# A change to a kernel

A Trainium2 kernel in Tile. Each change is traced through the code before it is run; then its result is given, and at the end why.

## The inputs

From the reference program:

~~~python
D_MODEL = 2048
BATCH = 1
SEQ = 256
DEPTH = 2
CHUNK = 64
N_MIXERS = 2
N_A = (DEPTH + N_MIXERS - 1) // N_MIXERS
N_B = DEPTH // N_MIXERS
NORM_EPS = 1e-6
SGU_BLOCK = 128
SGU_WIDTH = 2 * D_MODEL
SGU_GROUPS = 16
SGU_GROUP_DIM = SGU_WIDTH // SGU_GROUPS
MLA_HEADS = 16
Q_LORA_RANK = 448
KV_LORA_RANK = 512
QK_NOPE_DIM = 128
QK_ROPE_DIM = 64
V_HEAD_DIM = 128
MLA_WIDTH = MLA_HEADS * V_HEAD_DIM
ROPE_THETA = 10000.0
Q_BLOCK = 128
N_MIXERS_2 = 3
HEAD_DIM = 64
ROPE_DIM = HEAD_DIM // 4
ROPE_THETA_2 = 500000.0
NORM_EPS_2 = 1e-5
A_HEADS = D_MODEL // HEAD_DIM
A_KV_HEADS = A_HEADS // 8
A_GROUP = A_HEADS // A_KV_HEADS
A_WIDTH = A_HEADS * HEAD_DIM
A_KV_WIDTH = A_KV_HEADS * HEAD_DIM
A_IN = 2 * A_WIDTH + 2 * A_KV_WIDTH
A_WINDOW = 128
A_QBLOCK = 128
B_HEADS = D_MODEL // HEAD_DIM
B_KV_GROUPS = 4
B_GROUP = B_HEADS // B_KV_GROUPS
B_WIDTH = B_HEADS * HEAD_DIM
B_KV_WIDTH = B_KV_GROUPS * HEAD_DIM
B_N_BRANCH = 3
CMP_BLOCK = 32
CMP_STRIDE = 16
SLC_BLOCK = 64
def setup_inputs(seed=0):
    out = dict(first_inputs(seed))
    for name, value in second_inputs(seed + 1).items():
        if name != "x":
            out[name + "_2"] = value
    return out
def setup_inputs(seed=0):
    import zlib
    import numpy as np
    out = dict(_drawn_inputs(seed))
    spreads = {}
    factors = {'ada_b': 2.928,
     'sgu_norm_g': 5.804,
     'sgu_b_s': 4.799,
     'mla_q_norm_g': 8.0,
     'mla_kv_norm_g': 3.65,
     'norm_w_2': 8.0,
     'final_norm_w_2': 7.806,
     'a_sinks_2': 4.903,
     'b_cmp_k_pos_2': 8.0,
     'b_cmp_v_pos_2': 16.032}
    for name, (base, spread) in spreads.items():
        noise = np.random.default_rng([zlib.crc32(name.encode()), seed]).standard_normal(out[name].shape)
        drawn = base * np.exp(spread * noise) if base else spread * noise
        out[name] = __import__('jax').numpy.asarray(drawn.astype(out[name].dtype))
    for name, factor in factors.items():
        out[name] = (out[name] * factor).astype(out[name].dtype)
    return out
~~~

## The kernel

This version passes the check below. Parts that the changes do not touch are left out, as marked.

~~~python
from contextlib import ExitStack
import numpy as np
import concourse.bass as bass
import concourse.tile as tile
from concourse import mybir
F32 = mybir.dt.float32
F32R = mybir.dt.float32r
AF = mybir.ActivationFunctionType
ALU = mybir.AluOpType
AX = mybir.AxisListType.X
PSUM = bass.MemoryType.PSUM
P = 128
T = 256
# ... lines 14 to 16 left out
CST_COLS = {}
def _constants():
    parts = []
    col = 0
    def add(name, a):
        nonlocal col
        CST_COLS[name] = (col, col + a.shape[1])
        col += a.shape[1]
        parts.append(a.astype(np.float32))
    q = np.arange(P)[:, None]
    k = np.arange(P)[None, :]
    zero = np.zeros((P, P), np.float32)
    caus = np.where(k <= q, 0.0, NEG)
    add("ident", np.eye(P))
    add("band", np.where(k > q, 0.0, NEG))
    add("caus", caus)
    add("zero", zero)
    add("caus2", caus)
# ... lines 35 to 43 stand in the diff
    add("hsel", (np.arange(P)[:, None] // 16 == np.arange(8)[None, :]).astype(np.float32))
    inv2 = (np.float32(500000.0) ** (-np.arange(0, 16, 2, dtype=np.float32) / np.float32(16))).astype(np.float32)
    add("inv2", np.broadcast_to(inv2, (P, 8)))
    return np.ascontiguousarray(np.concatenate(parts, axis=1))
CST = _constants()
class Kern:
    def __init__(self, ctx, tc, aps):
# ... lines 51 to 55 left out
        self.wr = e(tc.tile_pool(name="wraw", bufs=3))
        self.wh = e(tc.tile_pool(name="whi", bufs=4))
        self.wl = e(tc.tile_pool(name="wlo", bufs=4))
        self.bp = e(tc.tile_pool(name="blk", bufs=28))
# ... lines 60 to 62 left out
        self.pa = e(tc.tile_pool(name="acc", bufs=3, space=PSUM))
        self.dp = e(tc.tile_pool(name="dram", bufs=1, space=bass.MemoryType.DRAM))
        self.last_w = None
        self.side, self.rate, self.due, self.mod, self.gp = [], 0.0, 0.0, {}, []
        self.px = e(tc.tile_pool(name="aux", bufs=5, space=PSUM))
    def blk(self, shape, dt=F32, name="b"):
        return self.bp.tile(shape, dt, tag="blk", name=name)
    def prob(self, name="p"):
        return self.pp.tile([P, 384], F32, tag="p", name=name)
    def acc(self, shape=None, name="acc"):
        return self.pa.tile(shape or [P, 512], F32, tag="acc", name=name)
    def aux(self, shape=None, name="aux"):
        return self.px.tile(shape or [P, 512], F32, tag="aux", name=name)
    def tiny(self, shape, name):
        return self.tp.tile(shape, F32, tag=name, name=name)
    def sm(self, shape, name):
        return self.sp.tile(shape, F32, tag=name, name=name)
    def setup(self):
        nc, cp, a = self.nc, self.cp, self.aps
        self.cst = cp.tile([P, CST.shape[1]], F32, name="cst")
        nc.scalar.dma_start(out=self.cst[:, 0:P], in_=a["cst"][:, 0:P])
        C = lambda n: self.cst[:, CST_COLS[n][0]:CST_COLS[n][1]]
        self.C = C
        self.ident = C("ident")
# ... lines 87 to 90 left out
        def ld(dst, src):
            nc.scalar.dma_start(out=dst, in_=src)
# ... lines 93 to 106 left out
        ps = self.aux()
        nc.tensor.transpose(ps[:, 0:104], r1[0:104, :], self.ident[0:104, 0:104])
        nc.tensor.transpose(ps[:, 104:200], r2[0:96, :], self.ident[0:96, 0:96])
# ... lines 110 to 116 left out
        self.kpos = cc[:, 104:120]
        self.vpos = cc[:, 120:136]
# ... lines 119 to 127 left out
        for j in range(4):
            self.w_dma(self.x[j], self.x_src(j))
    def w_dma(self, dst, src):
        prev = self.last_w
        if prev is None:
            self.last_w = self.nc.sync.dma_start(out=dst, in_=src)
        else:
            with self.tc.issue_after(prev.ins):
                self.last_w = self.nc.sync.dma_start(out=dst, in_=src)
    def x_src(self, j):
        return self.xd[:, j * 512:(j + 1) * 512].rearrange("(t p) n -> p t n", p=P)
    def reload_x(self, j):
        b = self.blk([P, 2, 512], F32, "xr")
        self.w_dma(b, self.x_src(j))
# ... lines 142 to 146 left out
    def hi_lo(self, hi, lo, src):
        self.nc.scalar.activation(hi, src, AF.Copy)
        self.nc.vector.tensor_tensor(lo, src, hi.bitcast(F32), op=ALU.subtract)
    def split_w(self, raw, p, kt, n):
        nc = self.nc
        parts = []
        m = kt // 2
        for b in range(2):
            s = raw[0:p, b * m * n:(b + 1) * m * n]
            hi = self.wh.tile([P, 1024], F32R, tag="h", name="whi")[0:p, 0:m * n]
            lo = self.wl.tile([P, 1024], F32R, tag="l", name="wlo")[0:p, 0:m * n]
            self.hi_lo(hi, lo, s)
            parts.append([x.rearrange("p (k n) -> p k n", k=m) for x in (hi, lo)])
        return lambda k: (parts[k // m][0][:, k % m, :], parts[k // m][1][:, k % m, :])
    def load_w(self, src):
        p, kt, n = src.shape
        raw = self.wr.tile([P, 2048], F32, tag="w", name="wraw")
        self.w_dma(raw[0:p, 0:kt * n].rearrange("p (k n) -> p k n", k=kt), src)
        return self.split_w(raw, p, kt, n)
    def mm3(self, out, lh, ll, rh, rl, start, stop):
        mm = self.nc.tensor.matmul
# ... lines 168 to 181 stand in the diff
        self.due += self.rate
        while self.due >= 1.0 and self.side:
            self.due -= 1.0
            if next(self.side[0], None) is None:
                self.side.pop(0)
        if not self.side:
            self.due = 0.0
# ... lines 189 to 194 left out
    def project(self, xT, w, c0, n, groups=None, ps=None, last=True):
        groups = range(len(xT)) if groups is None else groups
        first = ps is None
        ps = ps or [self.acc(name=f"acc{t}") for t in range(2)]
        for i, g in enumerate(groups):
            wt = self.load_w(self.wsrc(w, 4 * g, c0, n))
            self.xs_tile(ps, xT, 4 * g, wt, 4, n, first and i == 0, last and i == len(groups) - 1)
            self.tick()
        return ps
    def out_chunks(self, yT, w):
        for j in range(4):
            yield j, self.project(yT, w, j * 512, 512)
# ... lines 207 to 211 left out
    def rstd(self, out, ss, dim, eps):
        nc = self.nc
        n = ss.shape[1]
        nc.gpsimd.tensor_scalar(out, ss, 1.0 / dim, eps, op0=ALU.mult, op1=ALU.add)
        nc.gpsimd.tensor_tensor(out, out, self.mhalf[:, 0:n], op=ALU.pow)
    def sumsq(self, src, out):
        junk = self.sp.tile([P, 512], mybir.dt.bfloat16, tag="junk", name="junk")
        self.nc.scalar.activation(junk[:, 0:src.shape[1]], src, AF.Square, accum_out=out)
    def make_hT(self, src, gain, shift=None):
        return [self.hT_group(g, src, gain, shift) for g in range(KT // 4)]
    def hT_group(self, g, src, gain, shift=None):
        nc = self.nc
        if True:
            hi = self.blk([P, 4, T], F32R, "hT_hi")
            lo = self.blk([P, 4, T], F32R, "hT_lo")
            for h in range(2):
                ps = self.aux([P, 2, T])
                for kk in range(2):
                    for t in range(2):
                        nc.tensor.transpose(ps[:, kk, t * P:(t + 1) * P], src(t, 4 * g + 2 * h + kk), self.ident)
                if shift is not None:
                    tmp = self.blk([P, 2, T], F32, "hTt")
                for kk in range(2):
                    k = 4 * g + 2 * h + kk
                    gc = gain[:, k:k + 1]
                    if shift is None:
                        nc.scalar.activation(hi[:, 2 * h + kk, :], ps[:, kk, :], AF.Copy, scale=gc)
                        nc.vector.scalar_tensor_tensor(
                            lo[:, 2 * h + kk, :], ps[:, kk, :], gc, hi[:, 2 * h + kk, :].bitcast(F32),
                            op0=ALU.mult, op1=ALU.subtract)
                    else:
                        nc.vector.tensor_scalar(tmp[:, kk, :], ps[:, kk, :], gc, shift[:, k:k + 1],
                                                op0=ALU.mult, op1=ALU.add)
                if shift is not None:
                    self.hi_lo(hi[:, 2 * h:2 * h + 2, :], lo[:, 2 * h:2 * h + 2, :], tmp)
            return hi, lo
    def ada_acc(self, i, cols):
        nc, a = self.nc, self.aps
        acc = self.blk([P, 2, 512], F32, "adacc")
        for k2 in range(8):
            w = self.wr.tile([P, 2048], F32, tag="w", name="adaw")
            wv = w.rearrange("p (k s n) -> p k s n", k=2, s=2)
            for s, c0 in enumerate(cols):
                self.w_dma(wv[:, :, s, :], a["ada_w"][i, k2 * 256:(k2 + 1) * 256, c0:c0 + 512].rearrange(
                    "(k p) n -> p k n", p=P))
            for k in range(2):
                kk = 2 * k2 + k
                if kk == 0:
                    nc.scalar.activation(acc, wv[:, k], AF.Copy, scale=self.cond[:, 0:1])
                else:
                    nc.vector.scalar_tensor_tensor(acc, wv[:, k], self.cond[:, kk:kk + 1], acc,
                                                   op0=ALU.mult, op1=ALU.add)
            if k2 < 7:
                yield True
        self.acc_out = acc
# ... lines 267 to 285 left out
    def ada_gate(self, i):
        nc, a = self.nc, self.aps
        for half in range(2):
            c0 = 4096 + half * 1024
            yield from self.ada_acc(i, (c0, c0 + 512))
            gp = self.blk([P, 1024], F32, "gp")
# ... lines 292 to 329 left out
        for j, ps in self.out_chunks(yT, w):
# ... lines 331 to 343 left out
        self.gp = []
# ... lines 345 to 354 left out
    def sgu(self):
# ... lines 356 to 384 left out
        for q in range(2):
            w = self.blk([P, 8, P], F32, "wsT")
            for h in range(2):
                ps = self.aux([P, 4, P])
                for j in range(4):
                    nc.tensor.transpose(ps[:, j, :], wsv[:, 8 * q + 4 * h + j, :], self.ident)
# ... lines 391 to 394 left out
            wsT.append(w)
        stats = self.sm([P, 2, 8, 6], "bnst")
        v = []
        for j in range(8):
# ... lines 399 to 404 left out
            v.append(b)
# ... lines 406 to 408 left out
        rv = self.sm([P, 2], "vrstd")
        self.rstd(rv, mv[:, :, 1], 1.0, 1e-6)
        for j in range(8):
            gb = self.sp.tile([P, 512], F32, tag="ng", name="ng")
            nc.scalar.dma_start(out=gb, in_=a["sgu_norm_g"][0, j * 512:(j + 1) * 512].partition_broadcast(P))
            for t in range(2):
                nc.vector.scalar_tensor_tensor(v[j][:, t, :], v[j][:, t, :], mv[:, t, 0:1], gb,
                                               op0=ALU.subtract, op1=ALU.mult)
                nc.scalar.activation(v[j][:, t, :], v[j][:, t, :], AF.Copy, scale=rv[:, t:t + 1])
        u = []
        for j in range(8):
            ps = self.project(hT, win, j * 512, 512, [2, 3])
            b = part[8 + j]
            for t in range(2):
                nc.vector.tensor_tensor(b[:, t, :], ps[t], b[:, t, :], op=ALU.add)
                nc.scalar.activation(b[:, t, :], b[:, t, :], AF.Gelu)
                pm = self.aux()
                for g in range(2):
                    gg = 2 * j + g
                    s = slice(g * 256, (g + 1) * 256)
                    nc.tensor.matmul(pm[:, s], wsT[gg // 8][:, gg % 8, :], v[j][:, t, s], start=True, stop=True)
                    nc.vector.scalar_tensor_tensor(b[:, t, s], pm[:, s], self.bs[:, gg:gg + 1], b[:, t, s],
                                                   op0=ALU.add, op1=ALU.mult)
            u.append(b)
        yT = []
        for j in range(8):
            ps = self.project(hT, win, 8192 + j * 512, 512)
            zs = self.blk([P, 2, 512], F32, "zs")
            for t in range(2):
                nc.scalar.activation(zs[:, t, :], ps[t], AF.Silu)
                nc.vector.tensor_tensor(zs[:, t, :], zs[:, t, :], u[j][:, t, :], op=ALU.mult)
            yT.append(self.flip(zs))
        self.drain()
        self.side.append(self.ada_gate(0))
        self.rate = 1.0
        self.post_ada(0, yT, a["sgu_w_out"][0])
    def flip(self, src):
        nc = self.nc
        hi = self.blk([P, 4, T], F32R, "yT_hi")
        lo = self.blk([P, 4, T], F32R, "yT_lo")
        for h in range(2):
            ps = self.aux([P, 2, T])
            for kk in range(2):
                for t in range(2):
                    nc.tensor.transpose(ps[:, kk, t * P:(t + 1) * P],
                                        src[:, t, (2 * h + kk) * P:(2 * h + kk + 1) * P], self.ident)
            self.hi_lo(hi[:, 2 * h:2 * h + 2, :], lo[:, 2 * h:2 * h + 2, :], ps)
        return hi, lo
    def flip_f32(self, src):
        nc = self.nc
        res = self.blk([P, 4, T], F32, "zT")
        for h in range(2):
            ps = self.aux([P, 2, T])
            for kk in range(2):
                for t in range(2):
                    nc.tensor.transpose(ps[:, kk, t * P:(t + 1) * P], src(2 * h + kk, t), self.ident)
            nc.scalar.activation(res[:, 2 * h:2 * h + 2, :], ps, AF.Copy)
        return res
    def mla(self):
        nc, a = self.nc, self.aps
        win, wuq, wukv = a["mla_w_in"][0], a["mla_w_uq"][0], a["mla_w_ukv"][0]
        if 1 not in self.mod:
            self.side.append(self.ada_cols(1, range(4)))
            self.drain()
        xn = self.pre_ada(False)
        hT = self.make_hT(xn, *self.mod[1])
# ... lines 475 to 481 stand in the diff
            for t in range(2):
                nc.scalar.activation(ct[t][:, j * 512:(j + 1) * 512], ps[t], AF.Copy)
                if j == 0:
                    self.sumsq(ct[t][:, 0:448], ss[:, t, 0:1])
# ... lines 486 to 493 stand in the diff
        rq = self.sm([P, 2], "rq")
        rk = self.sm([P, 2], "rk")
        self.rstd(rq, sq[:, :, 0], 448, 1e-6)
        self.rstd(rk, sq[:, :, 1], 512, 1e-6)
        for t in range(2):
            nc.vector.tensor_scalar(ct[t][:, 0:448], ct[t][:, 0:448], rq[:, t:t + 1], None, op0=ALU.mult)
            nc.vector.tensor_scalar(ct[t][:, 448:960], ct[t][:, 448:960], rk[:, t:t + 1], None, op0=ALU.mult)
        lat = []
        for off, w, gc in ((0, 112, self.qg), (448, 128, self.kvg)):
            hi = self.blk([P, 4, T], F32R, "lat_hi")
            lo = self.blk([P, 4, T], F32R, "lat_lo")
            for h in range(2):
                ps = self.aux([P, 2, T])
                for kk in range(2):
                    k = 2 * h + kk
                    for t in range(2):
                        nc.tensor.transpose(ps[0:w, kk, t * P:(t + 1) * P],
                                            ct[t][:, off + k * w:off + (k + 1) * w], self.ident)
                    nc.scalar.activation(hi[0:w, k, :], ps[0:w, kk, :], AF.Copy, scale=gc[0:w, k:k + 1])
                    nc.vector.scalar_tensor_tensor(lo[0:w, k, :], ps[0:w, kk, :], gc[0:w, k:k + 1],
# ... lines 514 to 537 stand in the diff
            zs = self.blk([P, 2, 512], F32, "zs")
            for t in range(2):
                nc.scalar.activation(zs[:, t, :], ps[t], AF.Silu)
            zT.append(self.flip_f32(lambda k, t, zs=zs: zs[:, t, k * P:(k + 1) * P]))
        wq = wuq.rearrange("(k p) (h e) -> p k h e", p=112, e=192)
        wkv = wukv.rearrange("(k p) (h e) -> p k h e", p=P, e=256)
        def load_heads(src4):
            p, kt, h, e = src4.shape
            raw = self.wr.tile([P, 2048], F32, tag="w", name="wraw")
            rv = raw[0:p].rearrange("p (k h e) -> p k h e", k=kt, h=h)
# ... lines 548 to 568 stand in the diff
                ps = self.acc([P, 2, T])
                for i in range(2):
                    h = 2 * b + i
                    for k in range(4):
                        hs = slice(h * P, (h + 1) * P)
                        self.mm3(ps[:, i, :], w(k)[0][:, hs], w(k)[1][:, hs], xh[0:width, k, :],
                                 xl[0:width, k, :], k == 0, k == 3)
                self.hi_lo(dst_hi[:, 2 * b:2 * b + 2, :], dst_lo[:, 2 * b:2 * b + 2, :], ps)
        yT = []
        scale = float(192.0 ** -0.5)
# ... lines 579 to 602 stand in the diff
            v = self.blk([P, 2, 512], F32, "vv")
            for t in range(2):
                nc.scalar.activation(v[:, t, :], pv[t], AF.Copy)
            rq_ = qr[g]
            yh = self.blk([P, 4, T], F32R, "yT_hi")
# ... lines 608 to 614 stand in the diff
                ps = self.aux([P, 384], "sc")
                for t in range(2):
                    n = P * (t + 1)
# ... lines 618 to 626 stand in the diff
                                                   op0=ALU.add, op1=ALU.min, accum_out=nm[:, t:t + 1])
                    nc.scalar.activation(e, e, AF.Exp, bias=nm[:, t:t + 1], scale=-1.0, accum_out=ls[:, t:t + 1])
                nc.vector.reciprocal(ls, ls)
                self.norm_probs(pe, ls)
            def flip(h):
                pts[h] = self.flip_probs(pes.pop(h))
            def mix(h):
                hp, i = h // 2, h % 2
                if i == 0:
                    pos[hp] = self.aux([P, 2, T], "po")
                po, pT = pos[hp], pts.pop(h)
                vs = slice(h * P, (h + 1) * P)
                nc.tensor.matmul(po[:, i, :], v[:, 0, vs], pT[:, 0:256], start=True, stop=False)
                nc.tensor.matmul(po[:, i, P:T], v[:, 1, vs], pT[:, 256:384], start=False, stop=True)
                if i == 1:
                    y = self.blk([P, 2, T], F32, "y")
                    nc.vector.tensor_tensor(y, po, zT[g][:, 2 * hp:2 * hp + 2, :], op=ALU.mult)
                    self.hi_lo(yh[:, 2 * hp:2 * hp + 2, :], yl[:, 2 * hp:2 * hp + 2, :], y)
            self.pipeline(4, (0, softmax), (1, flip), (2, mix))
            yT.append((yh, yl))
        self.drain()
        self.post_ada(1, yT, a["mla_w_out"][0])
    def rope_tables(self):
        nc, a = self.nc, self.aps
        pi = self.cp.tile([P, 2], mybir.dt.int32, name="posi")
        self.w_dma(pi, a["positions_2"].rearrange("o (t p) -> p (o t)", p=P))
        pf = self.sm([P, 2], "posf")
        nc.vector.tensor_copy(pf, pi)
        ang = self.sm([P, 2, 8], "ang")
        for t in range(2):
            nc.vector.tensor_scalar(ang[:, t, :], self.C("inv2"), pf[:, t:t + 1], None, op0=ALU.mult)
        n = self.sm([P, 2, 8], "angn")
        magic = 12582912.0
        nc.vector.tensor_scalar(n, ang, 0.15915494309189535, None, op0=ALU.mult)
        nc.vector.tensor_scalar(n, n, magic, None, op0=ALU.add)
        nc.vector.tensor_scalar(n, n, magic, None, op0=ALU.subtract)
# ... lines 663 to 665 left out
        for c in (c1, c2, c3):
            nc.vector.scalar_tensor_tensor(ang, n, -c, ang, op0=ALU.mult, op1=ALU.add)
# ... lines 668 to 673 left out
        nc.vector.tensor_scalar(sh, ang, two_pi / 4, None, op0=ALU.add)
        nc.vector.tensor_scalar(wrap, sh, two_pi / 2, -two_pi, op0=ALU.is_gt, op1=ALU.mult)
        nc.vector.tensor_tensor(sh, sh, wrap, op=ALU.add)
        for dst, src in ((self.sin2, ang), (self.cos2, sh)):
            nc.vector.tensor_scalar(src, src, pi_lo, -pi_lo, op0=ALU.min, op1=ALU.max)
            nc.scalar.activation(dst, src, AF.Sin)
    def rope2(self, v, t):
        nc = self.nc
        v = v.rearrange("p h r d -> p (h r) d")
        n = v.shape[1]
        cb = self.cos2[:, t, :][:, None, :].to_broadcast([P, n, 8])
        sb = self.sin2[:, t, :][:, None, :].to_broadcast([P, n, 8])
        x1, x2 = v[:, :, 0:8], v[:, :, 8:16]
        w = self.blk([P, 4, 16, 8], F32, "rope2")[:, :, 0:n, :]
        nc.vector.tensor_tensor(w[:, 0], x1, cb, op=ALU.mult)
        nc.vector.tensor_tensor(w[:, 1], x2, sb, op=ALU.mult)
        nc.vector.tensor_tensor(w[:, 2], x2, cb, op=ALU.mult)
        nc.vector.tensor_tensor(w[:, 3], x1, sb, op=ALU.mult)
        nc.vector.tensor_tensor(x1, w[:, 0], w[:, 1], op=ALU.subtract)
        nc.vector.tensor_tensor(x2, w[:, 2], w[:, 3], op=ALU.add)
    def residual(self, i, yT, w):
# ... lines 695 to 697 left out
        for j, ps in self.out_chunks(yT, w):
# ... lines 699 to 701 left out
            x.append(b)
# ... lines 703 to 707 left out
    def norm_probs(self, pe, r):
        self.nc.vector.tensor_scalar(pe[:, 0:P], pe[:, 0:P], r[:, 0:1], None, op0=ALU.mult)
        self.nc.scalar.activation(pe[:, P:384], pe[:, P:384], AF.Copy, scale=r[:, 1:2])
    def evac(self, ps, r, n=512, func=AF.Copy, name="tok"):
# ... lines 712 to 715 left out
    def evac_dup(self, ps, r, off, n, name="dup"):
        res = []
        for t in range(2):
            b = self.blk([P, n, 2, 64], F32, name)
            src = ps[t][:, off:off + 64 * n].rearrange("p (h d) -> p h d", d=64)[:, :, None, :].to_broadcast(
                [P, n, 2, 64])
# ... lines 722 to 740 stand in the diff
        lo = self.blk([P, 4, T], F32R, "q_lo")
        for b in range(2):
            ps = self.aux([P, 2, T])
            for i in range(2):
                h = h0 + 2 * b + i
                for t in range(2):
                    nc.tensor.transpose(ps[:, i, t * P:(t + 1) * P], q[t][:, h].rearrange("p r d -> p (r d)"),
                                        self.ident)
            self.hi_lo(hi[:, 2 * b:2 * b + 2, :], lo[:, 2 * b:2 * b + 2, :], ps)
        return hi, lo
    def scores(self, out, q, h, t, keys):
        ts = slice(t * P, (t + 1) * P)
        self.nc.tensor.matmul(out, q[0][:, h, ts], keys, start=True, stop=False)
        self.nc.tensor.matmul(out, q[1][:, h, ts], keys, start=False, stop=True)
# ... lines 755 to 767 stand in the diff
    def layer_a(self):
        nc, a = self.nc, self.aps
        win = a["a_w_in_2"][0]
        hT = self.make_hT(self.x_blk, self.normw[0])
        r = [self.x_rstd(t, 1e-5) for t in range(2)]
        nsink = self.cp.tile([P, 32], F32, name="nsink")
        self.w_dma(nsink, a["a_sinks_2"][0].partition_broadcast(P))
        sink = self.cp.tile([P, 32], F32, name="sink")
        nc.vector.tensor_copy(sink, nsink)
        nc.vector.tensor_scalar(nsink, nsink, -1.0, None, op0=ALU.mult)
        ps = self.project(hT, win, 2048, 512)
        kd = self.evac_dup(ps, r, 0, 4)
        vz = self.blk([P, 2, 256], F32, "vz")
        self.values(vz, ps, r, 256)
# ... lines 782 to 788 stand in the diff
            zT.append(self.flip_f32(lambda k, t, zs=zs: zs[:, t, k * P:(k + 1) * P]))
        yT = []
        scale = 0.125
        for g in range(4):
            q = self.evac_dup(self.project(hT, win, g * 512, 512), r, 0, 8)
# ... lines 794 to 797 left out
            qd, pes, pts, pos = {}, {}, {}, {}
            def softmax(h):
# ... lines 800 to 802 left out
                pe = pes[h] = self.prob("pexp")
# ... lines 804 to 806 left out
                ps = self.aux([P, 384], "sc")
                for t in range(2):
# ... lines 809 to 811 left out
                    self.scores(o, qd[h // 4], h % 4, t, k2[:, g, 0:n])
# ... lines 813 to 821 left out
            def flip(h):
                pts[h] = self.flip_probs(pes.pop(h))
            def mix(h):
# ... lines 825 to 827 left out
                if hp == 0:
                    pos[h4] = self.aux([P, 2, T], "po")
                po = pos[h4]
                gs = slice(64 * g, 64 * g + 64)
                for b in range(2):
                    for i in range(2):
                        nc.tensor.matmul(po[64 * i:64 * i + 64, hp, b * P:T], vz[:, b, gs],
                                         pts[h - 1 + i][:, 256 * b:256 + P * b], start=(b == 0), stop=(b == 1))
                if hp == 1:
                    y = self.blk([P, 2, T], F32, "y")
                    nc.vector.tensor_tensor(y, po, zT[g][:, 2 * h4:2 * h4 + 2, :], op=ALU.mult)
                    self.hi_lo(yh[:, 2 * h4:2 * h4 + 2, :], yl[:, 2 * h4:2 * h4 + 2, :], y)
            self.pipeline(8, (0, softmax), (1, flip), (2, mix))
            yT.append((yh, yl))
        self.residual(2, yT, a["a_w_out_2"][0])
    def compress(self, kd, pos, w1, w2, out_cb):
        nc = self.nc
        kT = self.blk([P, 4, T], F32, "kcT")
        for gp in range(2):
            ps = self.aux([P, 2, T])
            for i in range(2):
                g = 2 * gp + i
                for t in range(2):
                    nc.tensor.transpose(ps[:, i, t * P:(t + 1) * P], kd[t][:, g].rearrange("p r d -> p (r d)"),
                                        self.ident)
            nc.scalar.activation(kT[0:64, 2 * gp:2 * gp + 2, :], ps[0:64], AF.Copy)
            nc.scalar.activation(kT[64:128, 2 * gp:2 * gp + 2, 0:255], ps[64:128, :, 1:256], AF.Copy)
        S = self.blk([P, 16, 60], F32, "cS")
        for lp in range(16):
            nc.vector.tensor_scalar(S[:, lp, :].rearrange("p (g c) -> p g c", g=4),
                                    kT[:, :, 2 * lp:2 * lp + 225:16], pos[:, lp:lp + 1], None, op0=ALU.add)
# ... lines 859 to 870 stand in the diff
        pt = self.aux([P, 2, 60])
        for k in range(2):
            nc.tensor.transpose(pt[:, k, :], hid[0:60, k * P:(k + 1) * P], self.ident[0:60, 0:60])
        for k in range(2):
            i = nc.vector.tensor_copy(hT[:, k, :, :, 0:15], pt[:, k, :].rearrange("p (g c) -> p g c", g=4)[
                :, :, None, :].to_broadcast([P, 4, 8, 15]))
            with self.tc.issue_after(i.ins):
                nc.vector.memset(hT[:, k, :, :, 15:16], 0.0)
        w2t = self.blk([P, 2, 2, 64], F32, "cw2")
# ... lines 880 to 885 stand in the diff
        hT = self.make_hT(self.x_blk, self.normw[1])
        r = [self.x_rstd(t, 1e-5) for t in range(2)]
        scale = 0.125
        ka = self.cp.tile([P, 4, 272], F32R, name="ka")
        zc = [self.blk([P, 8, P], F32, "zc") for _ in range(2)]
        ps = self.project(hT, win, 2048, 512)
        kcd = self.evac_dup(ps, r, 0, 4)
        vcd = self.evac_dup(ps, r, 256, 4)
        def kcmp(hTt, w2t):
            ps = self.aux([P, 64])
# ... lines 896 to 899 left out
            nc.scalar.activation(d, pv, AF.Copy)
            nc.vector.tensor_tensor(d[64:128], pv[64:128], d[64:128].bitcast(F32), op=ALU.subtract)
        def vcmp(hTt, w2t):
            for g in range(4):
                ps = self.aux([P, 64])
                for k in range(2):
                    nc.tensor.matmul(ps, hTt[:, k, g].rearrange("p h c -> p (h c)"), w2t[:, k, 0],
                                     start=(k == 0), stop=(k == 1))
# ... lines 908 to 913 stand in the diff
            ps = self.project(hT, win, c0, 512)
            kd = self.evac_dup(ps, r, 0, 4)
            vals.append(self.blk([P, 2, 256], F32, "vz"))
# ... lines 917 to 926 stand in the diff
        for n in (430, 430, 428, 428, 428):
            ps = self.project(hT, win, 3584 + done, n)
            for t in range(2):
                lo = done
                if lo == 0:
                    nc.scalar.activation(gates[:, t].rearrange("p b h -> p (b h)"), ps[t][:, 0:96], AF.Sigmoid,
                                         scale=r[t])
                    lo = 96
                while lo < done + n:
                    zlo = lo - 96
                    half = zlo // 1024
                    hi = min(done + n, 96 + (half + 1) * 1024)
# ... lines 939 to 944 stand in the diff
        yT = []
        for g in range(4):
            q = self.evac_dup(self.project(hT, win, g * 512, 512), r, 0, 8)
            for t in range(2):
# ... lines 949 to 954 left out
            qd, pes, pts, pos = {}, {}, {}, {}
            def softmax(h):
# ... lines 957 to 959 left out
                pe2 = pes[h] = [self.prob("pes"), self.prob("pew")]
                nm = self.tiny([P, 2, 2], "nmb")
                ls = self.tiny([P, 2, 2], "lsb")
                s0 = self.aux([P, 272], "sc0")
                for t in range(2):
                    n = P * (t + 1)
                    c0 = CST_COLS["zero"][0] if t else CST_COLS["caus"][0]
                    sa = s0[:, 0:144] if t == 0 else self.aux([P, 272], "sca")
                    self.scores(sa, qd[h // 4], h % 4, t, ka[:, g, 0:16 + n])
                    sb = s0[:, 144:272] if t == 0 else self.aux([P, T], "scb")
                    self.scores(sb, qd[h // 4], h % 4, t, kb[:, g, 0:n])
                    nc.vector.tensor_tensor_reduce(
                        cm[:, t, h, :], sa[:, 0:16], self.C("cmp")[:, t * 16:t * 16 + 16], -scale, 3.0e38,
                        op0=ALU.add, op1=ALU.min, accum_out=nmc[:, t, h:h + 1])
                    for w, (pe, s) in enumerate(zip(pe2, (sa[:, 16:16 + n], sb[:, 0:n]))):
# ... lines 975 to 977 left out
                        nc.scalar.activation(e, e, AF.Exp, bias=nm[:, w, t:t + 1], scale=-1.0,
                                             accum_out=ls[:, w, t:t + 1])
                nc.vector.reciprocal(ls, ls)
                nc.vector.tensor_tensor(ls, ls, gates[:, :, 1:3, H].rearrange("p t b -> p b t"), op=ALU.mult)
# ... lines 982 to 988 stand in the diff
                h4, hp = h // 4, h // 2 % 2
                if hp == 0:
                    pos[h4] = self.aux([P, 2, T], "po")
                po = pos[h4]
                gs = slice(64 * g, 64 * g + 64)
                for w, vv in enumerate((vs, vw)):
                    for b in range(2):
                        for i in range(2):
                            nc.tensor.matmul(po[64 * i:64 * i + 64, hp, b * P:T], vv[:, b, gs],
                                             pts[h - 1 + i][w][:, 256 * b:256 + P * b],
                                             start=(hp == 0 and w == 0 and b == 0),
                                             stop=(hp == 1 and w == 1 and b == 1))
                if hp == 1:
                    o = ob[h4] = self.blk([P, 2, T], F32, "ob")
                    nc.scalar.activation(o, po, AF.Copy)
# ... lines 1004 to 1006 left out
            nc.vector.scalar_tensor_tensor(fin, nmc, 1.0e28, nmc, op0=ALU.is_lt, op1=ALU.mult)
            nc.vector.tensor_tensor(cm, fin[:, :, :, None].to_broadcast([P, 2, 8, 16]), cm, op=ALU.subtract)
# ... lines 1009 to 1012 left out
            nc.vector.tensor_tensor(lc, lc, gates[:, :, 0, 8 * g:8 * g + 8], op=ALU.mult)
            nc.vector.tensor_tensor(cm, cm, lc[:, :, :, None].to_broadcast([P, 2, 8, 16]), op=ALU.mult)
            pt = self.aux([P, T], "ptc")
            for t in range(2):
                nc.tensor.transpose(pt[:, t * P:(t + 1) * P], cm[:, t].rearrange("p h c -> p (h c)"), self.ident)
            cT = self.blk([P, T], F32, "cT")
            nc.scalar.activation(cT, pt, AF.Copy)
            for h4 in range(2):
                po = self.aux([P, 2, T], "poc")
# ... lines 1022 to 1026 left out
                nc.vector.tensor_tensor(y, y, zT[g][:, 2 * h4:2 * h4 + 2, :], op=ALU.mult)
                self.hi_lo(yh[:, 2 * h4:2 * h4 + 2, :], yl[:, 2 * h4:2 * h4 + 2, :], y)
            yT.append((yh, yl))
        self.residual(None, yT, a["b_w_out_2"][0])
    def final(self):
        nc, a = self.nc, self.aps
        fw = []
        for h in range(2):
            b = self.blk([P, 1024], F32, "fw")
            self.w_dma(b, a["final_norm_w_2"][h * 1024:(h + 1) * 1024].partition_broadcast(P))
            fw.append(b)
        r = [self.x_rstd(t, 1e-5) for t in range(2)]
        for t in range(2):
            for j in range(4):
                x = self.x[j][:, t]
                nc.vector.scalar_tensor_tensor(x, x, r[t], fw[j // 2][:, (j % 2) * 512:(j % 2 + 1) * 512],
                                               op0=ALU.mult, op1=ALU.mult)
# ... lines 1044 to 1048 left out
def body(tc, layers=(0, 1, 2, 3), last=True, **aps):
    with ExitStack() as ctx:
# ... lines 1051 to 1062 left out
        if last:
# ... lines 1064 to 1066 left out
_INS = [
    "x", "c", "ada_w", "ada_b", "pre_g", "post_g", "sgu_w_in", "sgu_norm_g", "sgu_w_s", "sgu_b_s", "sgu_w_out",
    "mla_w_in", "mla_q_norm_g", "mla_kv_norm_g", "mla_w_uq", "mla_w_ukv", "mla_w_out", "positions_2", "norm_w_2",
    "final_norm_w_2", "a_w_in_2", "a_sinks_2", "a_w_out_2", "b_w_in_2", "b_cmp_k_pos_2", "b_cmp_k_w1_2",
    "b_cmp_k_w2_2", "b_cmp_v_pos_2", "b_cmp_v_w1_2", "b_cmp_v_w2_2", "b_w_out_2",
]
def kernel(**inputs):
# ... lines 1074 to 1077 left out
    for name in _INS + ["cst"]:
        arr = CST if name == "cst" else np.ascontiguousarray(inputs[name])
# ... lines 1080 to 1087 left out
~~~

## The check

Each version is built for the chip and then run in the instruction-level simulator with its race detector on. The run must end, and the outputs must be finite and agree with the reference within bounds. A version can fail by a data race, a semaphore race, a deadlock, NaN or inf, wrong values, a read of memory that it has not written, or a refusal by the build. The simulator fills memory that was never written with NaN and refuses most reads of bytes that still belong to an earlier tile. Tile gives a tile its slot at its first write; tiles of one tag take their slots in the order in which the code first writes them, while other ready work may be reordered; a deadlock over slots is found when the kernel is built.

## Change 1, to the kernel above

~~~diff
--- before.py
+++ after.py
@@ -35,9 +35,10 @@
     add("zero2", zero)
     add("chunk", np.where(k // 64 <= q // 64, 0.0, NEG))
     inv = (np.float32(10000.0) ** (-np.arange(0, 64, 2, dtype=np.float32) / np.float32(64))).astype(np.float32)
-    ang = (np.arange(T, dtype=np.float32)[None, :] * np.tile(inv, 4)[:, None]).astype(np.float32)
-    add("cos", np.cos(ang.astype(np.float64)))
-    add("sin", np.sin(ang.astype(np.float64)))
+    pos = np.arange(T, dtype=np.float32).reshape(2, P).T
+    ang = (pos[:, :, None] * np.tile(inv, 2)).astype(np.float32).astype(np.float64).reshape(P, P)
+    add("cos", np.cos(ang))
+    add("sin", np.sin(ang))
     c = np.arange(16)[None, :]
     add("cmp", np.concatenate(
         [np.where((c < 15) & (16 * c + 31 <= q + P * t), 0.0, NEG) for t in range(2)], axis=1))
@@ -168,14 +169,14 @@
         mm(out, lh, rh, start=start, stop=False)
         mm(out, lh, rl, start=False, stop=False)
         mm(out, ll, rh, start=False, stop=stop)
-    def xs_tile(self, ps, xT, k0, w, nk, n, first, last):
+    def xs_tile(self, ps, xT, k0, w, nk, n, first, last, p=P):
         for t in range(2):
             s = slice(t * P, (t + 1) * P)
             for k in range(nk):
                 wh, wl = w(k)
                 xh, xl = xT[(k0 + k) // 4]
                 kk = (k0 + k) % 4
-                self.mm3(ps[t][:, 0:n], xh[:, kk, s], xl[:, kk, s], wh, wl, first and k == 0, last and k == nk - 1)
+                self.mm3(ps[t][:, 0:n], xh[0:p, kk, s], xl[0:p, kk, s], wh, wl, first and k == 0, last and k == nk - 1)
     def wsrc(self, w, k0, c0, n, nk=4):
         return w[k0 * P:(k0 + nk) * P, c0:c0 + n].rearrange("(k p) n -> p k n", p=P)
     def tick(self):
@@ -475,7 +476,6 @@
         self.side.append(self.ada_gate(1))
         self.rate = 0.6
         ct = [self.blk([P, 1024], F32, f"ct{t}") for t in range(2)]
-        krd = self.blk([P, 2, 2, 4, 32], F32, "krd")
         ss = self.sm([P, 2, 3], "css")
         for j in range(2):
             ps = self.project(hT, win, j * 512, 512)
@@ -486,8 +486,6 @@
                     self.sumsq(ct[t][:, 448:512], ss[:, t, 1:2])
                 else:
                     self.sumsq(ct[t][:, 512:960], ss[:, t, 2:3])
-                    nc.scalar.activation(krd[:, t], ps[t][:, 448:512].rearrange("p (h e) -> p h e", h=2)[
-                        :, :, None, :].to_broadcast([P, 2, 4, 32]), AF.Copy)
         sq = self.sm([P, 2, 2], "css2")
         nc.vector.tensor_copy(sq[:, :, 0], ss[:, :, 0])
         nc.vector.tensor_tensor(sq[:, :, 1], ss[:, :, 1], ss[:, :, 2], op=ALU.add)
@@ -514,24 +512,23 @@
                                                    hi[0:w, k, :].bitcast(F32), op0=ALU.mult, op1=ALU.subtract)
             lat.append((hi, lo))
         (qh, ql), (kh, kl) = lat
-        cos, sin = self.C("cos"), self.C("sin")
-        cosb = cos[:, None, :].to_broadcast([P, 2, T])
-        sinb = sin[:, None, :].to_broadcast([P, 2, T])
-        def rope(ps):
-            r = self.blk([P, 4, T], F32, "rope")
-            s = self.blk([P, 4, T], F32R, "rope_s")
-            nc.vector.tensor_tensor(r[:, 0:2, :], ps, cosb, op=ALU.mult)
-            nc.vector.tensor_tensor(r[:, 2:4, :], ps, sinb, op=ALU.mult)
-            nc.vector.tensor_tensor(r[:, 0, :], r[:, 0, :], r[:, 3, :], op=ALU.subtract)
-            nc.vector.tensor_tensor(r[:, 1, :], r[:, 1, :], r[:, 2, :], op=ALU.add)
-            self.hi_lo(s[:, 0:2, :], s[:, 2:4, :], r[:, 0:2, :])
-            return s
-        ps = self.aux([P, 2, T])
-        for t in range(2):
-            for h in range(2):
-                nc.tensor.transpose(ps[:, h, t * P:(t + 1) * P], krd[:, t, h].rearrange("p r e -> p (r e)"),
-                                    self.ident)
-        kr = rope(ps)
+        tabs = [self.C(n).rearrange("p (t e) -> p t e", t=2) for n in ("cos", "sin")]
+        def rope(src, t):
+            n = src.shape[1]
+            w = self.blk([P, 2, n, 64], F32, "rope")
+            o = self.blk([P, n, 2, 64], F32, "roped")
+            for i in range(2):
+                nc.vector.tensor_tensor(w[:, i], src, tabs[i][:, t][:, None, :].to_broadcast([P, n, 64]), op=ALU.mult)
+            nc.vector.tensor_tensor(o[:, :, 0, 0:32], w[:, 0, :, 0:32], w[:, 1, :, 32:64], op=ALU.subtract)
+            nc.vector.tensor_tensor(o[:, :, 0, 32:64], w[:, 0, :, 32:64], w[:, 1, :, 0:32], op=ALU.add)
+            nc.scalar.activation(o[:, :, 1, :], o[:, :, 0, :], AF.Copy)
+            return o
+        krd = [rope(ct[t][:, 960:1024].rearrange("p (h e) -> p h e", h=1), t) for t in range(2)]
+        ps = self.aux([P, T])
+        for t in range(2):
+            nc.tensor.transpose(ps[:, t * P:(t + 1) * P], krd[t].rearrange("p h r e -> p (h r e)"), self.ident)
+        kr = self.blk([P, 2, T], F32R, "kr")
+        self.hi_lo(kr[:, 0], kr[:, 1], ps)
         zT = []
         for j in range(4):
             ps = self.project(hT, win, 1024 + j * 512, 512)
@@ -548,21 +545,6 @@
             for k in range(kt):
                 self.w_dma(rv[:, k], src4[:, k])
             return self.split_w(raw, p, kt, h * e)
-        def load_halves(src4):
-            raw = self.wr.tile([P, 2048], F32, tag="w", name="wraw")
-            rv = raw[0:112].rearrange("p (k h e) -> p k h e", k=4, h=8)
-            for k in range(4):
-                self.w_dma(rv[:, k], src4[:, k])
-            parts = []
-            for b in range(2):
-                hi = self.wh.tile([P, 1024], F32R, tag="h", name="whi")
-                lo = self.wl.tile([P, 1024], F32R, tag="l", name="wlo")
-                hv, lv = [m[0:112].rearrange("p (k a h e) -> p k a h e", k=2, a=2, h=8) for m in (hi, lo)]
-                for k in range(2):
-                    self.hi_lo(hv[:, k].rearrange("p a h e -> p h a e"), lv[:, k].rearrange("p a h e -> p h a e"),
-                               rv[:, 2 * b + k].rearrange("p h (a e) -> p h a e", a=2))
-                parts.append((hv, lv))
-            return parts
         def feat(w, x, width, dst_hi, dst_lo):
             xh, xl = x
             for b in range(2):
@@ -579,24 +561,24 @@
         qr = {}
         for g in range(4):
             if g % 2 == 0:
-                w = load_halves(wq[:, :, 4 * g:4 * g + 8, 128:192])
+                w = load_heads(wq[:, :, 4 * g:4 * g + 8, 128:192])
+                pq = [self.acc(name=f"acc{t}") for t in range(2)]
+                self.xs_tile(pq, [(qh, ql)], 0, w, 4, 512, True, True, 112)
+                self.tick()
+                rd = [rope(pq[t].rearrange("p (h e) -> p h e", h=8), t) for t in range(2)]
                 for gg in range(2):
-                    ps = self.acc([P, 2, T])
-                    for half in range(2):
-                        sel = lambda i, k: w[k // 2][i][:, k % 2, half, 4 * gg:4 * gg + 4, :].rearrange(
-                            "p h e -> p (h e)")
-                        for k in range(4):
-                            self.mm3(ps[:, half, :], sel(0, k), sel(1, k), qh[0:112, k, :], ql[0:112, k, :],
-                                     k == 0, k == 3)
-                    qr[g + gg] = rope(ps)
+                    qr[g + gg] = self.blk([P, 4, T], F32R, "qr")
+                    self.stack([m[:, 4 * gg:4 * gg + 4] for m in rd], qr[g + gg])
             w = load_heads(wq[:, :, 4 * g:4 * g + 4, 0:128])
             qnh = self.blk([P, 4, T], F32R, "qn_hi")
             qnl = self.blk([P, 4, T], F32R, "qn_lo")
             feat(w, (qh, ql), 112, qnh, qnl)
+            self.tick()
             w = load_heads(wkv[:, :, 4 * g:4 * g + 4, 0:128])
             knh = self.blk([P, 4, T], F32R, "kn_hi")
             knl = self.blk([P, 4, T], F32R, "kn_lo")
             feat(w, (kh, kl), 128, knh, knl)
+            self.tick()
             w = load_heads(wkv[:, :, 4 * g:4 * g + 4, 128:256])
             pv = [self.acc(name=f"acc{t}") for t in range(2)]
             self.xs_tile(pv, [(kh, kl)], 0, w, 4, 512, True, True)
@@ -608,7 +590,6 @@
             yl = self.blk([P, 4, T], F32R, "yT_lo")
             pes, pts, pos = {}, {}, {}
             def softmax(h):
-                rs = slice(32 * h, 32 * h + 32)
                 pe = pes[h] = self.prob("pexp")
                 nm = self.tiny([P, 2], "nm")
                 ls = self.tiny([P, 2], "ls")
@@ -618,9 +599,8 @@
                     ts = slice(t * P, (t + 1) * P)
                     o = ps[:, t * P:t * P + n]
                     self.mm3(o, qnh[:, h, ts], qnl[:, h, ts], knh[:, h, 0:n], knl[:, h, 0:n], True, False)
-                    for half in range(2):
-                        self.mm3(o, rq_[rs, half, ts], rq_[rs, 2 + half, ts], kr[rs, half, 0:n],
-                                 kr[rs, 2 + half, 0:n], False, half == 1)
+                    for i in range(2):
+                        nc.tensor.matmul(o, rq_[:, h, ts], kr[:, i, 0:n], start=False, stop=(i == 1))
                     e = pe[:, t * P:t * P + n]
                     c0 = CST_COLS["zero2"][0] if t else CST_COLS["chunk"][0]
                     nc.vector.tensor_tensor_reduce(e, o, self.cst[:, c0:c0 + n], -scale, 3.0e38,
@@ -722,19 +702,17 @@
             self.nc.scalar.activation(b, src, AF.Copy, scale=r[t])
             res.append(b)
         return res
-    def dup_keys(self, kd, dst_of):
+    def stack(self, kd, dst):
         nc = self.nc
         for gp in range(2):
             ps = self.aux([P, 2, T])
             for i in range(2):
-                g = 2 * gp + i
                 for t in range(2):
-                    nc.tensor.transpose(ps[:, i, t * P:(t + 1) * P], kd[t][:, g].rearrange("p r d -> p (r d)"),
-                                        self.ident)
-            for i in range(2):
-                d = dst_of(2 * gp + i)
-                nc.scalar.activation(d, ps[:, i, :], AF.Copy)
-                nc.vector.tensor_tensor(d[64:128], ps[64:128, i, :], d[64:128].bitcast(F32), op=ALU.subtract)
+                    nc.tensor.transpose(ps[:, i, t * P:(t + 1) * P],
+                                        kd[t][:, 2 * gp + i].rearrange("p r d -> p (r d)"), self.ident)
+            d = dst[:, 2 * gp:2 * gp + 2, :]
+            nc.scalar.activation(d, ps, AF.Copy)
+            nc.vector.tensor_tensor(d[64:128], ps[64:128], d[64:128].bitcast(F32), op=ALU.subtract)
     def dup_queries(self, q, h0):
         nc = self.nc
         hi = self.blk([P, 4, T], F32R, "q_hi")
@@ -755,13 +733,16 @@
     def values(self, dst, ps, r, off):
         for t in range(2):
             self.nc.scalar.activation(dst[:, t, :], ps[t][:, off:off + 256], AF.Copy, scale=r[t])
-    def flip_probs(self, pe):
+    def flip_probs(self, pe, dve=False):
         nc = self.nc
         pt = self.aux([P, 384], "pt")
         for b in range(3):
             nc.tensor.transpose(pt[:, b * P:(b + 1) * P], pe[:, b * P:(b + 1) * P], self.ident)
         pT = self.prob("pT")
-        nc.scalar.activation(pT, pt, AF.Copy)
+        if dve:
+            nc.vector.tensor_copy(pT, pt)
+        else:
+            nc.scalar.activation(pT, pt, AF.Copy)
         return pT
     def x_blk(self, t, k):
         return self.x[k // 4][:, t, (k % 4) * P:(k % 4 + 1) * P]
@@ -782,7 +763,7 @@
         for t in range(2):
             self.rope2(kd[t], t)
         k2 = self.blk([P, 4, T], F32R, "k2")
-        self.dup_keys(kd, lambda g: k2[:, g, :])
+        self.stack(kd, k2)
         zT = []
         for j in range(4):
             zs = self.evac(self.project(hT, win, 2560 + j * 512, 512), r, func=AF.Silu, name="zs")
@@ -859,12 +840,14 @@
         Sh = self.blk([P, 16, 60], F32R, "cSh")
         Sl = self.blk([P, 16, 60], F32R, "cSl")
         self.hi_lo(Sh, Sl, S)
+        yield
         ps = self.acc([P, 256])
         for half in range(2):
             wt = self.load_w(w1[half * 1024:(half + 1) * 1024, :].rearrange("(k p) n -> p k n", p=P))
             for k in range(8):
                 lp = 8 * half + k
                 self.mm3(ps[0:60, :], Sh[:, lp, :], Sl[:, lp, :], *wt(k), lp == 0, lp == 15)
+        yield
         hid = self.blk([P, 256], F32, "chid")
         nc.scalar.activation(hid[0:60, :], ps[0:60, :], AF.Gelu_apprx_tanh)
         hT = self.blk([P, 2, 4, 8, 16], F32, "chT")
@@ -880,6 +863,7 @@
         for dup in range(2):
             self.w_dma(w2t[:, :, dup, :], w2.rearrange("(k p) n -> p k n", p=P))
         out_cb(hT, w2t)
+        yield
     def layer_b(self):
         nc, a = self.nc, self.aps
         win = a["b_w_in_2"][0]
@@ -908,6 +892,10 @@
                 for h in range(8):
                     nc.vector.tensor_scalar(zc[g // 2][:, 4 * (g % 2) + h // 2, 64 * (h % 2):64 * (h % 2) + 64], ps,
                                             self.C("hsel")[:, h:h + 1], None, op0=ALU.mult)
+        mlps = [self.compress(kcd, self.kpos, a["b_cmp_k_w1_2"][0], a["b_cmp_k_w2_2"][0], kcmp),
+                self.compress(vcd, self.vpos, a["b_cmp_v_w1_2"][0], a["b_cmp_v_w2_2"][0], vcmp)]
+        for m in mlps:
+            next(m)
         kb = self.blk([P, 4, T], F32R, "kb")
         vals = []
         for c0, dst in ((2560, ka[:, :, 16:272]), (3072, kb)):
@@ -917,10 +905,10 @@
             self.values(vals[-1], ps, r, 256)
             for t in range(2):
                 self.rope2(kd[t], t)
-            self.dup_keys(kd, lambda g, dst=dst: dst[:, g, :])
+            self.stack(kd, dst)
         vs, vw = vals
-        self.compress(kcd, self.kpos, a["b_cmp_k_w1_2"][0], a["b_cmp_k_w2_2"][0], kcmp)
-        self.compress(vcd, self.vpos, a["b_cmp_v_w1_2"][0], a["b_cmp_v_w2_2"][0], vcmp)
+        for m in mlps:
+            next(m)
         gates = self.cp.tile([P, 2, 3, 32], F32, name="gates")
         zs = [self.blk([P, 1024], F32, f"zs{i}") for i in range(4)]
         done = 0
@@ -939,6 +927,9 @@
                     nc.scalar.activation(zs[2 * t + half][:, zlo - half * 1024:hi - 96 - half * 1024],
                                          ps[t][:, lo - done:hi - done], AF.Silu, scale=r[t])
                     lo = hi
+            if done == 0:
+                for m in mlps:
+                    next(m)
             done += n
         zT = [self.flip_f32(lambda k, t, j=j: zs[2 * t + j // 2][:, (j % 2) * 512 + k * P:(j % 2) * 512 + (k + 1) * P])
               for j in range(4)]
@@ -982,7 +973,7 @@
                 for w, pe in enumerate(pe2):
                     self.norm_probs(pe, ls[:, w, :])
             def flip(h):
-                pts[h] = [self.flip_probs(pe) for pe in pes.pop(h)]
+                pts[h] = [self.flip_probs(pe, w == 1) for w, pe in enumerate(pes.pop(h))]
             def mix(h):
                 if h % 2 == 0:
                     return
~~~

### Trace

1. The diff in order, without judgement.
 a. `cos`/`sin` constants become [128, 128], laid out (t, e).
 b. `xs_tile` gains `p=P` and slices `xh[0:p, ...]`.
 c. `mla`: `krd` and its activations go; `rope(src, t)` now works token-major on tag `blk`; `kr` is [P, 2, T].
 d. `load_halves` goes; `load_heads`, `pq` (two `acc` tiles), `stack` and two ticks arrive.
 e. Softmax: two plain matmuls on `rq_` and `kr` replace six.
 f. `dup_keys` becomes `stack`; `flip_probs` gains a `dve` path.
 g. `compress` becomes a generator with three yields.
 h. `layer_b` runs its two compressions in three phases: before the key loop, after it, and after the first gates projection.

2. Constants. `pos` is [128, 2] with pos[p, t] = 128t + p. `np.tile(inv, 2)` has 64 entries, so `ang` is [128, 2, 64], reshaped to 128 x 128. The view `"p (t e) -> p t e"` with t=2 gives e=64. For p=5, t=1, e=40 the angle is 133·inv[8]. The offsets of later constants follow from `CST_COLS`. Consistent.

3. Rope arithmetic: is the pairing right? `w[:, 0]` is src·cos and `w[:, 1]` is src·sin. Columns 0:32 take x1·cos − x2·sin, and 32:64 take x2·cos + x1·sin. Both halves use the same 32 frequencies. `o[:, :, 1, :]` copies `o[:, :, 0, :]`, so all of `o` is written before any transpose. With n=8, `w` is 2·8·64 = 1024 floats and `o` is 8·2·64 = 1024, 4 KiB each, the size of the existing [P, 4, T] tiles. `src` from `pq` is the only PSUM input of its multiply, within the one-PSUM-input limit for VectorE in the Trainium skill's PSUM page.

4. Who writes columns 960:1024 of `ct`? `nc.scalar.activation(ct[t][:, j * 512:(j + 1) * 512], ps[t], AF.Copy)` at j=1 covers 512:1024. The norm multiplies touch 0:448 and 448:960 only. The rope key stays unnormalised, the same source as the removed `ps[t][:, 448:512]`.

5. Query weights. `wq[:, :, 4g:4g+8, 128:192]` has p=112, kt=4, h=8, e=64, so kt·n = 2048 fills `raw`. `split_w` cuts two 1024-wide halves over 112 partitions, and `xs_tile(..., 112)` reads `qh[0:112, ...]`, the rows that `hi[0:w, k, :]` wrote. The unwritten rows 112:128 are not read. `pq` takes two of the three `acc` slots and is read by `rope` before `feat` needs many more. Both `rd` tiles feed both `qr` tiles through `m[:, 4 * gg:4 * gg + 4]`. No trouble there.

6. Score algebra. `stack` leaves the rounded query in rows 0:64 and its remainder in 64:128, since each transposed head is duplicated along r. `kr[:, 0]` is the duplicated key's high part and `kr[:, 1]` its low part. The two matmuls give (qh+ql)·kh + (qh+ql)·kl. The start belongs to the `mm3` just before, and the stop falls at i=1. The group is complete.

7. `stack` in layers A and B: `dst[:, 2 * gp:2 * gp + 2, :]` of `k2`, `kb` and `ka[:, :, 16:272]` has shape [P, 2, 256], matching `ps`. `flip_probs(pe, w == 1)` only moves one evacuation to VectorE, which may read PSUM and write SBUF.

8. `compress`, phase one. It writes `kT`, `S`, `Sh`, `Sl` and yields with `Sh`, `Sl` live. Tag `blk` has 28 slots. `hT` holds 8, `zc` 2, `kcd`/`vcd` 4, perhaps 4 for `x`; adding the first compression's four gives about 22. No `acc` is held, so the key loop's projections have three slots. Phase one closes.

9. Phase two. After the key loop, `next(m)` runs `ps = self.acc([P, 256])` and its matmuls for each generator, then yields. The reader, `nc.scalar.activation(hid[0:60, :], ps[0:60, :], AF.Gelu_apprx_tanh)`, sits after that yield. Two `acc` tiles, A (keys) and B (values), are therefore still to be read. The pool is `tile_pool(name="acc", bufs=3, space=PSUM)`.

10. The next code is the gates loop with n=430: `ps = self.project(hT, win, 3584 + done, n)`. `project` makes two more tiles of tag `acc`. Its first matmuls, t=0 of group 0, give `acc0` the third slot. At t=1 `acc1` needs a fourth. Slots: A, B, acc0, none left. Can A be freed first, by moving its Gelu ahead of the projection?

11. The Gelu's output is `hid = self.blk([P, 256], F32, "chid")`, its first write in tag `blk`. Phase three runs under `if done == 0:` after the projection's evacuation. That evacuation writes `zs[2 * t + half]` first: lo=96 to 430 lies in half 0, so `zs[0]` at t=0 and `zs[2]` at t=1, also tag `blk`. The `zs` list is created earlier, but a slot comes at first write. Tiles of one tag are first written in code order, so `hid` must follow `zs[0]` and `zs[2]`. `zs[2]` reads `ps[1]`, which is `acc1`.

12. The cycle: `acc1` waits for A or B to be released; A's release waits for the Gelu into `hid`; `hid` waits its turn in `blk` behind `zs[2]`; `zs[2]` waits for `acc1`. Could B be freed otherwise? Its only reader is the second generator's Gelu, whose `hid` is later still. Could `acc0` leave? Its last groups need weight tiles: `whi` has 4 buffers, two per group, so group 2 waits for group 0's t=1 matmuls, which write `acc1`. Even with `acc0` finished and released, its evacuation would have to precede; the weight ring stops that too.

13. Would the old code meet this? It ran each compression to its end before the gates projection, so at most one `acc` was held across one Gelu. The yield between matmuls and Gelu is what adds the two held banks.

14. Weighing: the arithmetic and layout changes check out. The slot cycle depends on three buffers and code order alone, not on timing, so it should be met on every schedule, while the kernel is built. The forecast is a deadlock over the `acc` slots in `layer_b`.

Verdict before the run: it deadlocks (chance of passing: 7 in 100).

### Result

The version deadlocked.

~~~text
DeadlockException: Deadlock detected!
Tile whi_13062 (needed by I-13064, InstActivation from kernel.py::149) is waiting for a slot of tag 'h' of pool 'whi' (bufs=4); all of that tag's slots are held by whi_12994, whi_12998, whi_13028, whi_13032.
Tile acc1_12991 (needed by I-13014, InstMatmult from kernel.py::169) is waiting for a slot of tag 'acc' of pool 'acc' (bufs=3); all of that tag's slots are held by acc0_12990, acc_12847, acc_12916.
If the tiles on a line above must be live at the same time, raise bufs= for their tag or give some of them another tag.
  line 1075, in kernel: with tile.TileContext(nc) as tc:
~~~

## Trying a fix

Steps 9 to 12 found it: `acc_12847` and `acc_12916` are the suspended compressions' accumulators, `acc0_12990` takes the third slot, and `acc1_12991` waits. `whi_13062` is the weight ring of step 12. The repair must write `hid` before `compress` yields, ahead of `zs`.

~~~diff
--- before.py
+++ after.py
@@ -848,7 +848,7 @@
                 lp = 8 * half + k
                 self.mm3(ps[0:60, :], Sh[:, lp, :], Sl[:, lp, :], *wt(k), lp == 0, lp == 15)
-        yield
         hid = self.blk([P, 256], F32, "chid")
         nc.scalar.activation(hid[0:60, :], ps[0:60, :], AF.Gelu_apprx_tanh)
+        yield
         hT = self.blk([P, 2, 4, 8, 16], F32, "chT")
         pt = self.aux([P, 2, 60])
~~~

Each Gelu now reads its accumulator before the gates projection, so both `acc` slots come free without waiting for `zs`. Three yields remain, so the three `next` calls still match. Two `hid` tiles live across the first gates chunk; with `hT`, `zc`, `vals`, two `zs` and perhaps four for x, about 20 of 28 `blk` slots are used, and a few more in phase three. A fault hidden behind the build's stop remains the main risk. Chance of passing: 86 in 100.

The patched version passed the check.

The run bears out that freeing both sums before the gates projection ends the deadlock; the patched version was not run on a chip. The patch cures the fault for the check and gives up only the Gelu's place in phase three. "The repair must write `hid` before `compress` yields" is too strong: a tag of its own for `hid` would also break the link to `zs[2]`. The forecast's "perhaps four for x" guesses at left-out lines. Its count also lists `zc`, which has no slot until `vcmp` first writes it in phase three, and omits `kb`, which holds one.

## Why change 1 failed

The deciding rule is Tile's: a tile gets its slot at its first write, and tiles of one tag are first written in code order. An instruction that would free an `acc` slot can therefore be held back by its output's turn in `blk`. Before the change `compress` ran from its matmuls through the Gelu with no other code between them, so each `hid` came ahead of every `zs` write and no sum stayed unread across a projection.

On a chip. The build stops while the instructions are being ordered, so no program exists and nothing reaches a chip.

The trace in hindsight. The cause was reached as forecast; steps 9 to 12 decided it. One count is false: step 1d speaks of two ticks, and the diff adds three `self.tick()` lines; the forecast does not rest on it. Step 14's "three buffers and code order alone" leaves out the ring of four weight tiles that step 12 used.

Step 8 rested on a guess, "perhaps 4 for `x`", and its "about 22" counts one generator's tiles; the second adds its own `Sh` and `Sl`. It also counts `zc` as held in phase one, although its two tiles are first written in `vcmp`, in phase three, and a slot comes only at the first write. The patched version passes with the same phase one, so that doubt is settled. It also carries the rope, stacking and score changes of steps 2 to 7 unchanged, though no run tested any of them alone.

To carry over. When a function becomes a generator, list the tiles still unread at each yield, count those of each tag with what the interleaved code allocates against that tag's bufs, and check whether the releasing instruction's output tile must wait, in its own tag, behind the code that needs the slot.
